# A change to a kernel

A Trainium2 kernel in raw Bass. Each change is traced through the code before it is run; then its result is given, and at the end why.

## The inputs

From the reference program:

~~~python
D_MODEL = 1024
BATCH = 1
SEQ = 256
DEPTH = 2
DEC_BATCH = 8
DEC_SEQ = 16
PAST_LEN = 512
CHUNK = 64
Q_BLOCK = 128
HEAD_DIM = 64
H_SB = 6
H_FOX = 6
H_DSA = 6
MIX_W = 6 * 64
IDX_HEADS = 4
IDX_DIM = 64
TOPK_MAX = 256
N_BRANCH = 3
D_FF = 2816
ROPE_THETA = 10000.0
EPS = 1e-6
FFN_RES = 0.5
N_MOD = 9
N_NORM = 6
SPLIT_SIZES = (3 * MIX_W, 3 * MIX_W, H_FOX, 3 * MIX_W, IDX_HEADS * IDX_DIM, IDX_DIM, IDX_HEADS, N_BRANCH * D_MODEL)
N_IN = 9 * MIX_W + H_FOX + IDX_HEADS * IDX_DIM + IDX_DIM + IDX_HEADS + N_BRANCH * D_MODEL
kernel_name = 'hybrid_streaming_sb_fox_dsa_step'
_drawn_inputs = setup_inputs
def setup_inputs(seed: int = 0) -> dict:
    key = jax.random.key(seed)
    ks = jax.random.split(key, 21)
    def nrm(k, shape):
        return jax.random.normal(k, shape, dtype=jnp.float32)
    kv_sb = (DEPTH, DEC_BATCH, PAST_LEN, H_SB, HEAD_DIM)
    kv_fox = (DEPTH, DEC_BATCH, PAST_LEN, H_FOX, HEAD_DIM)
    kv_dsa = (DEPTH, DEC_BATCH, PAST_LEN, H_DSA, HEAD_DIM)
    return {
        'x_prompt': nrm(ks[0], (BATCH, SEQ, D_MODEL)),
        'x_sample': nrm(ks[1], (DEC_BATCH, DEC_SEQ, D_MODEL)),
        'cache_sb_k': nrm(ks[2], kv_sb),
        'cache_sb_v': nrm(ks[3], kv_sb),
        'cache_fox_k': nrm(ks[4], kv_fox),
        'cache_fox_v': nrm(ks[5], kv_fox),
        'cache_fox_logf': jax.nn.log_sigmoid(1.0 + 0.5 * nrm(ks[6], (DEPTH, DEC_BATCH, PAST_LEN, H_FOX))),
        'cache_dsa_k': nrm(ks[7], kv_dsa),
        'cache_dsa_v': nrm(ks[8], kv_dsa),
        'cache_dsa_kidx': nrm(ks[9], (DEPTH, DEC_BATCH, PAST_LEN, IDX_DIM)),
        'c_prompt': nrm(ks[10], (BATCH, D_MODEL)),
        'c_sample': nrm(ks[11], (DEC_BATCH, D_MODEL)),
        'norm_g': 1.0 + 0.05 * nrm(ks[12], (DEPTH, N_NORM, D_MODEL)),
        'w_ada': nrm(ks[13], (DEPTH, D_MODEL, N_MOD * D_MODEL)) * (0.5 * D_MODEL ** -0.5),
        'b_ada': 0.02 * nrm(ks[14], (DEPTH, N_MOD * D_MODEL)),
        'ffn_w_in': nrm(ks[15], (DEPTH, 2, D_MODEL, 2 * D_FF)) * D_MODEL ** -0.5,
        'ffn_w_out': nrm(ks[16], (DEPTH, 2, D_FF, D_MODEL)) * D_FF ** -0.5,
        'w_in': nrm(ks[17], (DEPTH, D_MODEL, N_IN)) * D_MODEL ** -0.5,
        'b_forget': 1.0 + 0.1 * nrm(ks[18], (DEPTH, H_FOX)),
        'w_branch': nrm(ks[19], (DEPTH, N_BRANCH, MIX_W, D_MODEL)) * MIX_W ** -0.5,
        'w_out': nrm(ks[20], (DEPTH, D_MODEL, D_MODEL)) * D_MODEL ** -0.5,
    }
def setup_inputs(seed=0):
    import zlib
    import numpy as np
    out = dict(_drawn_inputs(seed))
    spreads = {}
    factors = {}
    for name, (base, spread) in spreads.items():
        noise = np.random.default_rng([zlib.crc32(name.encode()), seed]).standard_normal(out[name].shape)
        drawn = base * np.exp(spread * noise) if base else spread * noise
        out[name] = __import__('jax').numpy.asarray(drawn.astype(out[name].dtype))
    for name, factor in factors.items():
        out[name] = (out[name] * factor).astype(out[name].dtype)
    return out
~~~

## The kernel

This version passes the check below. Parts that the changes do not touch are left out, as marked.

~~~python
import concourse.bass as bass
from concourse import mybir
from contextlib import ExitStack, contextmanager
ALU = mybir.AluOpType
ACT = mybir.ActivationFunctionType
AXX = mybir.AxisListType.X
F32 = mybir.dt.float32
P = 128
D = 1024
KD = D // P
NPROMPT = 256
NB = 8
NT = 16
NSAMPLE = NB * NT
T = NPROMPT + NSAMPLE
TT = T // P
DEPTH = 2
PAST = 512
KEYS = PAST + NT
PC = PAST // P
NH = 6
HD = 64
NPAIR = NH // 2
MIX = NH * HD
NBR = 3
SB, FOX, DSA = range(NBR)
# ... lines 27 to 33 left out
TOPK_P = NPROMPT // 4
TOPK_S = KEYS // 4
NEG = -1e30
TAKEN = -3e38
COL_QKV = [0, 3 * MIX, 6 * MIX + NH]
COL_F = 6 * MIX
# ... lines 40 to 47 stand in the diff
U_IN = [N_ADA0, 0]
# ... lines 49 to 55 left out
UNITS = U_OUT[1] + N_OUT
# ... lines 57 to 62 stand in the diff
            return ctx.enter_context(nc.sbuf_tensor(name, [P, width], F32))
        def sem(name):
            return ctx.enter_context(nc.semaphore(name))
        X = sb("X", KD * T)[:, :].rearrange("p (k t) -> p k t", k=KD)
# ... lines 67 to 69 left out
        RING = sb("RING", 2 * 4096)
        QKT = sb("QKT", NBR * 2 * NPAIR * NPROMPT)[:, :].rearrange(
            "p (r i a t) -> p r i a t", r=NBR, i=2, a=NPAIR)
        QBLK = sb("QBLK", NBR * NPAIR * NB * 32)[:, :].rearrange(
            "p (r a b c) -> p r a b c", r=NBR, a=NPAIR, b=NB)
        OTR = sb("OT", NBR * NPAIR * T)
        OT = OTR[:, :].rearrange("p (g t) -> p g t", t=T)
# ... lines 77 to 79 left out
        MASKS = sb("MASKS", 3 * 2 * NPROMPT)[:, :].rearrange("p (r q k) -> p r q k", r=3, q=2)
        IDENT = sb("IDENT", P)
# ... lines 82 to 86 left out
        BSB = sb("BSB", KEYS)
# ... lines 88 to 92 left out
        DMB = sb("DMB", 2 * NPROMPT)[:, :].rearrange("p (q k) -> p q k", q=2)
        QC = sb("QC", 2 * 96)[:, :].rearrange("p (s c) -> p s c", s=2)
        OU = sb("OU", P)
        ST = sb("ST", 64)
# ... lines 97 to 101 left out
        def qr(off, n):
            return QR[:, off:off + n]
# ... lines 104 to 112 left out
        QK = qr(0, NBR * TT * 2 * MIX).rearrange("p (r t c) -> p r t c", r=NBR, t=TT)
        VT = qr(6912, NBR * TT * MIX).rearrange("p (r t c) -> p r t c", r=NBR, t=TT)
        QX = 10368
# ... lines 116 to 121 stand in the diff
        KI2 = OTR[:, o:o + TT * P].rearrange("p (t c) -> p t c", t=TT); o += TT * P
        KIC = OTR[:, o:o + PC * NB * HD].rearrange("p (c w) -> p c w", c=PC); o += PC * NB * HD
        assert o <= NBR * NPAIR * T
# ... lines 125 to 128 left out
        QIT = qr(o, 2 * NPROMPT).rearrange("p (a t) -> p a t", a=2); o += 2 * NPROMPT
        KITP = qr(o, NPROMPT); o += NPROMPT
        assert o <= 6912
# ... lines 132 to 143 stand in the diff
        def by_parity(ap, h, heads, width):
# ... lines 145 to 148 left out
        PS = ctx.enter_context(nc.psum_tensor("PS", [P, 8, 512], F32))
        g_s = nc.dram_tensor("scr_g_sample", (NB * NH, KEYS), F32, kind="Internal").ap()
        g_p = nc.dram_tensor("scr_g_prompt", (NH, NPROMPT), F32, kind="Internal").ap()
        m_s = nc.dram_tensor("scr_mask_sample", (NSAMPLE, KEYS), F32, kind="Internal").ap()
# ... lines 153 to 170 left out
        qk_ready, qk_free = sem("qk_ready"), sem("qk_free")
# ... lines 172 to 176 left out
        msk_ready, msk_stored = sem("msk_ready"), sem("msk_stored")
        s_ready, z_ready, e_ready = sem("ps_ready"), sem("pz_ready"), sem("pe_ready")
        p_done, pt_ready, pt_copied = sem("p_probs_ready"), sem("ppt_ready"), sem("ppt_copied")
        po_ready, po_copied = sem("ppo_ready"), sem("ppo_copied")
        k_full = [sem("k_full0"), sem("k_full1")]
        v_full = [sem("v_full0"), sem("v_full1")]
        k_used, o_ready, o_free = sem("k_used"), sem("o_ready"), sem("o_free")
        pv_ready, ou_ready = sem("pv_ready"), sem("ou_ready")
        kt_ready, kt_free = sem("kt_ready"), sem("kt_free")
# ... lines 186 to 192 stand in the diff
        block = ctx.enter_context(nc.Block())
        def settle(eng):
            eng.sem_inc(settled, 1)
        @contextmanager
        def loop(eng, start, end):
            settle(eng)
            with eng.Fori(start, end) as i:
                yield i
        def chained(eng, chain):
            n = [0]
            def begin():
                settle(eng)
                eng.sem_clear(chain)
                n[0] = 0
            def link(ins):
                n[0] += 1
                ins.then_inc(chain, 1)
                eng.wait_ge(chain, n[0])
            return begin, link
        def sample_cols(ap):
            return ap[:, :, NPROMPT:T].rearrange("p k (b t) -> p k b t", b=NB)
        @contextmanager
# ... lines 215 to 230 stand in the diff
                         t["x_prompt"].rearrange("o (t p) d -> p (o t) d", p=P)).then_inc(in_x, 16)
            sp.dma_start(qr(2048, 1024), t["x_sample"].rearrange("b t d -> (b t) d")).then_inc(in_x, 16)
# ... lines 233 to 235 left out
            sp.dma_start(IDENT[:, :], t["k_ident"]).then_inc(in_k, 16)
            sp.dma_start(ROPE, t["k_rope"]).then_inc(in_k, 16)
            sp.dma_start(BSB[0:96, :], t["k_bsb"]).then_inc(in_k, 16)
# ... lines 239 to 257 left out
            def swiglu_weights(l, f, before, beside=None):
# ... lines 259 to 283 left out
                with loop(sp, 1, 4) as mp:
                    sp.wait_ge(half_used, l * 8 + mp + 4 * f)
# ... lines 286 to 292 stand in the diff
                sp.dma_start(BF[:, :], t["b_forget"][bass.ds(l, 1), :].to_broadcast([P, NH])).then_inc(bf_full, 16)
# ... lines 294 to 337 left out
                sp.dma_start(g_s, GX[0:48, :]).then_inc(g_stored, 16)
                sp.wait_ge(g_ready, l * 2 + 2)
                sp.dma_start(g_p, RSTD[0:NH, 0:NPROMPT]).then_inc(g_stored, 16)
                def gates(g):
# ... lines 342 to 398 stand in the diff
                w = t["w_out"][l].rearrange("(k p) n -> p k n", p=P)
# ... lines 400 to 406 left out
        def _(pe):
# ... lines 408 to 411 left out
            for g in range(6):
                pe.wait_ge(xt_free, g + 1)
                for j in range(4):
                    k, tt = 4 * (g % 2) + j, g // 2
# ... lines 416 to 484 left out
            def swiglu_out(l, f):
                u = U_OUT[f]
                pe.wait_ge(gu_free, l * 44 + (22 * f + 24))
                with loop(pe, 0, 4) as mp:
                    for half in range(2):
                        full(l, u + half, mp)
                        w = ring((u + half) % 2, NFF // 2, 256)
                        for m in range(2):
                            if half == 0:
                                pe.wait_ge(y_free, l * 24 + mp * 2 + (Y_BASE[f] + m + 1))
                            for k in range(NFF // 2):
                                mm = pe.matmul(PS[:, m, 0:T], w[:, k, m * P:(m + 1) * P],
                                               HID[:, half * (NFF // 2) + k, :],
                                               start=(half == 0 and k == 0), stop=(half == 1 and k == NFF // 2 - 1))
                            if half == 1:
# ... lines 500 to 506 stand in the diff
                for a in range(N_ADA0):
# ... lines 508 to 538 left out
                def gate_tile(n, bank):
                    u = U_GATE + n // 3
                    if n % 3 == 0:
                        full(l, u)
                    if n >= 2 and bank < 4:
                        pe.wait_ge(gate_taken, l * 24 + n - 1)
                    w = ring(u % 2, KD, MIX)
                    for k in range(KD):
                        mm = pe.matmul(PS[:, bank, 0:T], w[:, k, (n % 3) * P:(n % 3 + 1) * P], H[:, k, :],
                                       start=(k == 0), stop=(k == KD - 1))
                    mm.then_inc(gate_ready, 1)
                for n in range(GATES[0]):
                    gate_tile(n, n % 2)
                pe.wait_ge(rope_done, l + 1)
# ... lines 553 to 560 stand in the diff
                            mm.then_inc(qk_ready, 1)
# ... lines 562 to 564 left out
                for tt in range(2):
                    pe.wait_ge(it_free, l * 8 + (tt + 1))
                    for a in range(2):
                        pe.transpose(PS[:, 5 + tt, a * P:(a + 1) * P], IDX[:, tt, a * P:(a + 1) * P], IDENT[:, :])
                    pe.transpose(PS[:, 5 + tt, 2 * P:3 * P], KI2[:, tt, :], IDENT[:, :]).then_inc(it_ready, 1)
# ... lines 570 to 574 left out
                pe.transpose(PS[:, 6, 0:P], KI2[:, 2, :], IDENT[:, :]).then_inc(it_ready, 1)
                pe.wait_ge(ki_full, l * 64 + 64)
                for bp in range(4):
                    pe.wait_ge(it_free, l * 8 + (5 + bp))
# ... lines 579 to 585 stand in the diff
                    for h in range(IH):
# ... lines 587 to 591 left out
                for h in range(IH):
# ... lines 593 to 599 left out
                    if h in (1, 2):
                        pe.wait_ge(relu_ready, l * 6 + 1)
# ... lines 602 to 610 stand in the diff
# ... lines 611 to 618 left out
                for it in range(6):
# ... lines 620 to 637 left out
                    for h in range(NH):
                        for kt in range(2):
                            mm = pe.matmul(PS[64 * (h % 2):64 * (h % 2) + 64, 7, (h // 2) * P:(h // 2 + 1) * P],
                                           VT[:, r, kt, h * HD:(h + 1) * HD],
                                           PTP[:, (h % 2) * NPAIR + h // 2, kt, :],
# ... lines 643 to 699 stand in the diff
# ... lines 700 to 723 left out
            for g in range(6):
                pe.wait_ge(xt_free, 6 + g + 1)
                for j in range(4):
                    k, tt = 4 * (g % 2) + j, g // 2
# ... lines 728 to 730 left out
        def _(act):
            begin, link = chained(act, ach)
# ... lines 733 to 757 left out
            def shift_prompt(l, i):
                for k in range(KD):
                    act.wait_ge(hs_ready, l * 24 + (8 * i + k + 1))
                    A(H[:, k, 0:NPROMPT], H[:, k, 0:NPROMPT], ACT.Identity, bias=MOD[:, 3 * i * KD + k, 0:1]).then_inc(h_ready, 1)
# ... lines 762 to 767 left out
            def take_y(l, i, base):
                for m in range(KD):
                    act.wait_ge(y_ready, l * 24 + (base + m + 1))
# ... lines 771 to 777 stand in the diff
# ... lines 778 to 808 left out
                def take_gate(n, bank):
                    act.wait_ge(gate_ready, l * 24 + (n + 1))
                    A(G[:, n, :], PS[:, bank, 0:T], ACT.Sigmoid).then_inc(gate_taken, 1)
                act.wait_ge(p_free, l * 30 + 33)
                for name, r, src in (("sb_k", SB, QK), ("sb_v", SB, VT), ("fox_k", FOX, QK), ("fox_v", FOX, VT),
# ... lines 814 to 819 left out
                    act.dma_start(t[f"o_{name}_p"][l].rearrange("o (t p) h d -> p (o t) (h d)", p=P),
                                  src[:, r, 0:2, cols]).then_inc(stored, 16)
                    act.dma_start(t[f"o_{name}_s"][l].rearrange("b t h d -> (b t) (h d)"), src[:, r, 2, cols]).then_inc(stored, 16)
                act.dma_start(t["o_dsa_kidx_p"][l].rearrange("o (t p) d -> p (o t) d", p=P), IDX[:, 0:2, IH * HD:IH * HD + HD]).then_inc(kidx_stored, 16)
                act.dma_start(t["o_dsa_kidx_s"][l].rearrange("b t d -> (b t) d"), IDX[:, 2, IH * HD:IH * HD + HD]).then_inc(kidx_stored, 16)
# ... lines 825 to 835 stand in the diff
                                link(A(QBLK[0:64, r, :, :, 0:NT], src[0:64], ACT.Copy))
                                A(QBLK[64:128, r, :, :, NT:2 * NT], src[64:128], ACT.Copy).then_inc(qk_free, 1)
                            n += 1
                act.wait_ge(qip_zero, l + 1)
                for tt in range(2):
                    act.wait_ge(it_ready, l * 8 + (tt + 1))
                    begin()
                    link(A(QIT[:, :, tt * P:(tt + 1) * P], PS[:, 5 + tt, 0:2 * P].rearrange("p (a t) -> p a t", a=2), ACT.Copy))
                    A(KITP[:, tt * P:(tt + 1) * P], PS[:, 5 + tt, 2 * P:3 * P], ACT.Copy).then_inc(it_free, 1)
                act.wait_ge(it_ready, l * 8 + 3)
                begin()
                for par in range(2):
                    s = slice(64 * par, 64 * par + 64)
                    for h in range(IH):
                        dst = QIP[s, h, :].rearrange("p (i c) -> p i c", c=160)[:, :, NT * par:NT * par + NT]
                        src = PS[s, 5, h * P:(h + 1) * P].rearrange("p (i z t) -> p i z t", z=2, t=NT)[:, :, par, :]
# ... lines 852 to 857 left out
                src = PS[:, 6, 0:P].rearrange("p (i z t) -> p i z t", z=2, t=NT)
# ... lines 859 to 863 left out
                for n in range(6):
# ... lines 865 to 869 left out
                    else:
                        A(RL[:, 0:KEYS].rearrange("p (s k) -> p s k", s=2), PS[:, 4 + 2 * (n % 2):6 + 2 * (n % 2), 0:264],
                          ACT.Relu, scale=1 / 16).then_inc(relu_ready, 1)
# ... lines 873 to 880 stand in the diff
                    act.wait_ge(z_ready, l * 6 + (it + 1))
                    if r == SB:
# ... lines 883 to 892 left out
                    for g in range(3):
                        act.wait_ge(pt_ready, l * 18 + (3 * it + g + 1))
                        A(PTP[:, 2 * g:2 * g + 2, :, :], PS[:, 5 + (3 * it + g) % 2, :].rearrange("p (h k q) -> p h k q", h=2, k=2),
                          ACT.Copy).then_inc(pt_copied, 1)
# ... lines 897 to 922 stand in the diff
# ... lines 923 to 927 left out
            for g in range(6):
                act.wait_ge(xt_ready, 6 + g + 1)
                k0, tt = 4 * (g % 2), g // 2
                A(qr(tt * 1024 + k0 * P, 512), PS[:, g % 2, :], ACT.Copy).then_inc(xt_free, 1)
# ... lines 932 to 936 left out
        def _(dve):
            begin, link = chained(dve, vch)
# ... lines 939 to 1038 left out
            def reverse_product(out, factors, zero):
# ... lines 1040 to 1057 stand in the diff
                V.tensor_copy(BG[:, :], PS[:, 7, 0:120]).then_inc(bg_free, 1)
# ... lines 1059 to 1085 left out
                reverse_scan(GX[0:48, 0:KEYS - 1], GS[0:48, 1:KEYS], ZERO[0:48, 1:KEYS], 0).then_inc(g_ready, 1)
                link(V.memset(RSTD[0:NH, NPROMPT - 1:NPROMPT], 0.0))
                reverse_scan(RSTD[0:NH, 0:NPROMPT - 1], VAR[0:NH, 1:NPROMPT], ZERO[0:NH, 1:NPROMPT], 0).then_inc(g_ready, 1)
                dve.wait_ge(g_stored, l * 32 + 32)
                for tt in range(TT):
# ... lines 1091 to 1097 stand in the diff
                    link(V.tensor_copy(QI2[:, :, z * HD:(z + 1) * HD], IDX[:, 2, 0:IH * HD].rearrange("p (h d) -> p h d", h=IH)))
                dve.sem_inc(dup_ready, 1)
                V.memset(QIP, 0.0).then_inc(qip_zero, 1)
                for qt in range(2):
# ... lines 1102 to 1106 left out
                    for h in range(1, IH):
                        ins = V.scalar_tensor_tensor(out=ISC[:, 0:256], in0=by_parity(RL, h, IH, 256), scalar=w[:, h:h + 1],
                                                     in1=ISC[:, 0:256], op0=ALU.mult, op1=ALU.add)
# ... lines 1110 to 1116 stand in the diff
                begin()
# ... lines 1118 to 1131 stand in the diff
                    r, qt = it // 2, it % 2
                    begin()
# ... lines 1134 to 1136 left out
                    for z in range(2):
                        S = PS[:, 2 * z:2 * z + 2, :].rearrange("p b (h k) -> p (b h) k", h=2)[:, 0:NPAIR, :]
                        bias = (MASKS[:, 0, qt, :], None, DMB[:, qt, :])[r]
                        bias = GB[:, z::2, :] if r == FOX else bias[:, None, :].to_broadcast([P, NPAIR, NPROMPT])
# ... lines 1141 to 1144 left out
                    if r == SB:
# ... lines 1146 to 1149 left out
                        V.tensor_tensor(EP[:, :, 0:NPROMPT - 1], EP[:, :, 0:NPROMPT - 1], ZP[:, :, 0:NPROMPT - 1],
                                        ALU.mult).then_inc(p_done, 1)
                        dve.wait_ge(p_done, l * 6 + (it + 1))
                    else:
# ... lines 1154 to 1156 left out
                        link(V.reciprocal(ST[:, 16:16 + NH], ST[:, 8:8 + NH]))
# ... lines 1158 to 1223 stand in the diff
                        dve.wait_ge(br_ready, l * 24 + m * 3 + (n + 1))
                        g = G[:, m + n * KD, :]
                        dst = MG[:, m, :] if n == 0 else MGT
                        V.tensor_tensor(dst, PS[:, n, 0:T], g, ALU.mult).then_inc(br_free, 1)
# ... lines 1228 to 1278 left out
~~~

## The check

Each version is built for the chip and then run in the instruction-level simulator with its race detector on. The run must end, and the outputs must be finite and agree with the reference within bounds. A version can fail by a data race, a semaphore race, a deadlock, NaN or inf, wrong values, a read of memory that it has not written, or a refusal by the build. The simulator fills memory that was never written with NaN and refuses most reads of bytes that still belong to an earlier tile.

## Change 1, to the kernel above

~~~diff
--- before.py
+++ after.py
@@ -40,8 +40,10 @@
 COL_IDX = 9 * MIX + NH
 NIDX = IH * HD + HD + IH
 COL_GATE = COL_IDX + NIDX
-GATES = [6, 8, 9, 16]
-GATE_AT = [16, 18, 20, 21, 22, 23, 24]
+GATES = [6, 8, 9]
+GATE_AT = [9, 10, 11, 12, 13, 14, 15]
+GATE_STEP = {s: GATE_AT[6] + s for s in range(9)}
+ROUND_STEP = {s: 2 for s in range(8)}
 N_IN, N_OUT, N_PROJ, N_GATE, N_BRANCH, N_WOUT = 11, 8, 10, 8, 4, 2
 N_ADA = 18
 N_ADA0 = 6
@@ -57,6 +59,7 @@
 assert UNITS % 2 == 0
 Y_BASE = [0, 2 * KD, KD]
 NSTEP = NB * NBR
+assert TOPK_P % 8 == 0 and TOPK_S // 8 == 2 * NB
 def program(nc, t):
     with ExitStack() as ctx:
         def sb(name, width):
@@ -116,6 +119,9 @@
         GS, GX, LFC = qr(QX, KEYS), qr(QX + KEYS, KEYS), qr(QX + 2 * KEYS, PC * 48)
         RT = qr(QX, 2304)
         RL, ISC, WK = qr(QX, 1024), qr(QX + 1024, KEYS), qr(QX + 1024 + KEYS, KEYS)
+        KNT = [RING[:, 3072:4096], RING[:, 7168:8192]]
+        KNT = [KNT[r // 2][:, (r % 2) * MIX:(r % 2 + 1) * MIX].rearrange("p (a t) -> p a t", a=NPAIR) for r in range(NBR)]
+        WKS = RING[:, 7168 + MIX:7168 + MIX + KEYS]
         M8 = ST[:, 56:64]
         IDX = OTR[:, 0:TT * NIDX].rearrange("p (t c) -> p t c", t=TT)
         o = TT * NIDX
@@ -132,12 +138,13 @@
         ZP, EP, LP = (qr(i * 1536, 1536).rearrange("p (h k) -> p h k", h=NH) for i in range(3))
         PTP = qr(3 * 1536, 1536).rearrange("p (h k q) -> p h k q", h=NH, k=2)
         GB = qr(QX, 1536).rearrange("p (h k) -> p h k", h=NH)
-        KC = qr(0, 3840).rearrange("p (s c w) -> p s c w", s=2, c=PC + 1)
-        VC = qr(3840, 3840).rearrange("p (s c w) -> p s c w", s=2, c=PC + 1)
-        KT = qr(7680, NPAIR * KEYS).rearrange("p (a k) -> p a k", a=NPAIR)
-        o = 7680 + NPAIR * KEYS
-        ZS, ES0, ES1, LS, BFX, BDX = (qr(o + i * KEYS, KEYS) for i in range(6))
+        KC = qr(0, 3072).rearrange("p (s c w) -> p s c w", s=2, c=PC)
+        VC = qr(3072, 3840).rearrange("p (s c w) -> p s c w", s=2, c=PC + 1)
+        KT = qr(6912, NPAIR * KEYS).rearrange("p (a k) -> p a k", a=NPAIR)
+        o = 6912 + NPAIR * KEYS
+        ZS, ES0, ES1, LS, BX0, BX1 = (qr(o + i * KEYS, KEYS) for i in range(6))
         ES = (ES0, ES1)
+        BX = (BX0, BX1)
         PTS = qr(o + 6 * KEYS, 480).rearrange("p (c q) -> p c q", q=96)
         o += 6 * KEYS + 480
         assert o <= 12960
@@ -186,7 +193,7 @@
         qc_ready, ss_ready, zs_ready, es_ready = sem("qc_ready"), sem("ss_ready"), sem("zs_ready"), sem("es_ready")
         ps_ready = sem("sprobs_ready")
         st_ready, st_copied = sem("st_ready"), sem("st_copied")
-        bfx_full, bdx_full = sem("bfx_full"), sem("bdx_full")
+        bx_full = [sem("bx_full0"), sem("bx_full1")]
         gate_ready, gate_taken = sem("gate_ready"), sem("gate_taken")
         br_ready, br_free, mg_ready = sem("br_ready"), sem("br_free"), sem("mg_ready")
         out_ready, out_stored = sem("out_ready"), sem("out_stored")
@@ -215,16 +222,6 @@
         def by_two(eng, start, end):
             with loop(eng, start // 2, end // 2) as half:
                 yield half * 2
-        def sweep(eng, step):
-            step(0, 0)
-            step(0, 1)
-            with by_two(eng, 0, NB - 2) as b0:
-                for j in range(2, 8):
-                    step(b0, j)
-            for j in range(2, 6):
-                step(NB - 2, j)
-        def has(b0, j):
-            return not isinstance(b0, int) or 0 <= b0 * NBR + j < NSTEP
         @block.sync
         def _(sp):
             sp.dma_start(qr(0, 2048).rearrange("p (t d) -> p t d", t=2),
@@ -286,7 +283,7 @@
                     load(u, ffn_out(l, f, u, mp, 0))
                     sp.wait_ge(y_ready, l * 24 + mp * 2 + Y_BASE[f])
                     load(u + 1, ffn_out(l, f, u + 1, mp, 1))
-            with sp.Fori(0, DEPTH) as l:
+            for l in range(DEPTH):
                 sp.wait_ge(bg_free, l + 1)
                 sp.dma_start(BGR[0:72, :], t["b_ada"][l].rearrange("(m p) -> m p", p=P)).then_inc(bg_full, 16)
                 sp.dma_start(BGR[72:120, :], t["norm_g"][l].rearrange("n (k p) -> (n k) p", p=P)).then_inc(bg_full, 16)
@@ -342,57 +339,61 @@
                     u = U_GATE + g
                     sp.wait_ge(gate_ready, l * 24 + 3 * (g - 1))
                     load(u, by_k(u, w, COL_GATE + g * MIX, MIX))
-                for g in range(2, 7):
+                for g in range(2, 4):
                     gates(g)
                 sp.wait_ge(g_stored, l * 32 + 32)
                 sp.wait_ge(is_done, l + 1)
                 sp.dma_start(GB, g_p.rearrange("(o h) k -> o h k", o=1).to_broadcast([P, NH, NPROMPT])).then_inc(gb_full, 16)
-                sp.wait_ge(msk_ready, l * 3 + 3)
-                sp.dma_start(m_s, WK).then_inc(msk_stored, 16)
-                gates(7)
+                gates(4)
                 sp.wait_ge(stored, l * 208 + 208)
                 settle(sp)
                 sp.wait_ge(po_copied, l * 6 + 6)
-                sp.wait_ge(msk_stored, l * 16 + 16)
                 settle(sp)
-                def load_keys(b0, j):
-                    b, r = b0 + j // 3, j % 3
-                    st = l * NSTEP + b0 * 3 + j
+                def load_keys(s):
+                    r, b = divmod(s, NB)
                     ck = t[("cache_sb_k", "cache_fox_k", "cache_dsa_k")[r]]
-                    nk = t[("o_sb_k_s", "o_fox_k_s", "o_dsa_k_s")[r]]
-                    sp.wait_ge(k_used, st + 1)
+                    sp.wait_ge(k_used, l * NSTEP + s + 1)
                     settle(sp)
-                    sp.dma_start(KC[:, j % 2, 0:PC, :],
-                                 ck[l, b].rearrange("(c p) h d -> p c (h d)", p=P)).then_inc(k_full[j % 2], 16)
-                    sp.dma_start(KC[0:NT, j % 2, PC, :], nk[l, b].rearrange("t h d -> t (h d)")).then_inc(k_full[j % 2], 16)
+                    sp.dma_start(KC[:, s % 2, :, :],
+                                 ck[l, b].rearrange("(c p) h d -> p c (h d)", p=P)).then_inc(k_full[s % 2], 16)
                     if r != SB:
-                        sp.wait_ge(zs_ready, st)
+                        sp.wait_ge(zs_ready, l * NSTEP + s + 1)
                         settle(sp)
                     for h in range(NH):
                         if r == FOX:
-                            sp.dma_start(BFX[h * NT:(h + 1) * NT, :],
-                                         g_s[bass.ds(b * NH + h, 1), :].to_broadcast([NT, KEYS])).then_inc(bfx_full, 16)
+                            sp.dma_start(BX[s % 2][h * NT:(h + 1) * NT, :],
+                                         g_s[b * NH + h:b * NH + h + 1, :].to_broadcast([NT, KEYS])).then_inc(bx_full[s % 2], 16)
                         if r == DSA:
-                            sp.dma_start(BDX[h * NT:(h + 1) * NT, :],
-                                         m_s[bass.ds(b * NT, NT), :]).then_inc(bdx_full, 16)
-                def load_step(b0, j):
-                    b, r = b0 + j // 3, j % 3
-                    if has(b0, j + 1):
-                        load_keys(b0, j + 1)
+                            sp.dma_start(BX[s % 2][h * NT:(h + 1) * NT, :],
+                                         m_s[b * NT:(b + 1) * NT, :]).then_inc(bx_full[s % 2], 16)
+                def load_step(s):
+                    r, b = divmod(s, NB)
+                    if s + 1 == 2 * NB:
+                        sp.wait_ge(msk_stored, l * 16 + 16)
+                        settle(sp)
+                    if s + 1 < NSTEP:
+                        load_keys(s + 1)
                     cv = t[("cache_sb_v", "cache_fox_v", "cache_dsa_v")[r]]
                     nv = t[("o_sb_v_s", "o_fox_v_s", "o_dsa_v_s")[r]]
-                    sp.wait_ge(pv_ready, l * NSTEP + b0 * 3 + (j + 1))
+                    sp.wait_ge(pv_ready, l * NSTEP + s + 1)
                     settle(sp)
-                    sp.dma_start(VC[:, j % 2, 0:PC, :],
-                                 cv[l, b].rearrange("(c p) h d -> p c (h d)", p=P)).then_inc(v_full[j % 2], 16)
-                    sp.dma_start(VC[0:NT, j % 2, PC, :], nv[l, b].rearrange("t h d -> t (h d)")).then_inc(v_full[j % 2], 16)
-                load_keys(0, 0)
-                sweep(sp, load_step)
+                    sp.dma_start(VC[:, s % 2, 0:PC, :],
+                                 cv[l, b].rearrange("(c p) h d -> p c (h d)", p=P)).then_inc(v_full[s % 2], 16)
+                    sp.dma_start(VC[0:NT, s % 2, PC, :], nv[l, b].rearrange("t h d -> t (h d)")).then_inc(v_full[s % 2], 16)
+                load_keys(0)
+                for s in range(NSTEP):
+                    load_step(s)
+                    if s in GATE_STEP and GATE_STEP[s] % 3 == 0 and GATE_STEP[s] // 3 + 1 < N_GATE and s:
+                        gates(GATE_STEP[s] // 3 + 1)
+                    if s == NB:
+                        sp.wait_ge(msk_ready, l * 3 + 3)
+                        sp.dma_start(m_s, WKS).then_inc(msk_stored, 16)
                 w = t["w_branch"][l].rearrange("n (k p) d -> p (n k) d", p=P)
                 for i in range(N_BRANCH):
                     u = U_BRANCH + i
                     if i < 2:
                         sp.wait_ge(gate_ready, l * 24 + 21 + 3 * i)
+                        sp.wait_ge(msk_stored, l * 16 + 16)
                     else:
                         sp.wait_ge(br_ready, l * 24 + 6 * (i - 1))
                     load(u, by_k(u, w, i * 256, 256, k=9))
@@ -500,7 +501,7 @@
                                 mm.then_inc(y_ready, 1)
                         if half == 0:
                             mm.then_inc(half_used, 1)
-            with pe.Fori(0, DEPTH) as l:
+            for l in range(DEPTH):
                 mean_square(l, 0)
                 pe.wait_ge(bg_full, l * 32 + 32)
                 pe.transpose(PS[:, 7, 0:120], BGR[0:120, :], IDENT[0:120, 0:120]).then_inc(bg_ready, 1)
@@ -553,8 +554,8 @@
                 n = 0
                 for r in range(NBR):
                     for tt in range(TT):
-                        for i in range(2 if tt < 2 else 1):
-                            pe.wait_ge(qk_free, l * 15 + (n + 1))
+                        for i in range(2):
+                            pe.wait_ge(qk_free, l * 18 + (n + 1))
                             for a in range(NPAIR):
                                 mm = pe.transpose(PS[:, 3 + n % 2, a * P:(a + 1) * P],
                                                   QK[:, r, tt, i * MIX + a * P:i * MIX + (a + 1) * P], IDENT[:, :])
@@ -579,7 +580,7 @@
                     for c in range(PC):
                         mm = pe.transpose(PS[:, 5 + bp % 2, c * P:(c + 1) * P], KIC[:, c, bp * P:(bp + 1) * P], IDENT[:, :])
                     mm.then_inc(it_ready, 1)
-                pe.wait_ge(qk_free, l * 15 + 17)
+                pe.wait_ge(qk_free, l * 18 + 20)
                 pe.wait_ge(gate_taken, l * 24 + GATES[0])
                 pe.wait_ge(it_free, l * 8 + 4)
                 for qt in range(2):
@@ -602,9 +603,7 @@
                         for n in range(GATES[h - 1], GATES[h]):
                             gate_tile(n, n % 2)
                 pe.wait_ge(relu_ready, l * 6 + 6)
-                for n in range(GATES[2], GATES[3]):
-                    gate_tile(n, n % 2)
-                pe.wait_ge(gate_taken, l * 24 + GATES[3])
+                pe.wait_ge(gate_taken, l * 24 + GATES[2])
                 def prompt_scores(it):
                     r, qt = it // 2, it % 2
                     if it:
@@ -643,57 +642,65 @@
                                            start=(kt == 0), stop=(kt == 1))
                     mm.then_inc(po_ready, 1)
                 pe.wait_ge(po_copied, l * 6 + 6)
-                def turn(b0, j):
-                    s = j % 2
-                    pe.wait_ge(k_full[s], l * (NSTEP * 16) + b0 * 48 + 32 * (j // 2 + 1))
-                    pe.wait_ge(kt_free, l * NSTEP + b0 * 3 + (j + 1))
+                def turn(s):
+                    pe.wait_ge(k_full[s % 2], l * (NSTEP * 8) + 16 * (s // 2 + 1))
+                    pe.wait_ge(kt_free, l * NSTEP + s + 1)
                     for a in range(NPAIR):
                         for c in range(PC):
-                            pe.transpose(PS[:, a, c * P:(c + 1) * P], KC[:, s, c, a * P:(a + 1) * P], IDENT[:, :])
-                    for a in range(NPAIR):
-                        mm = pe.transpose(PS[:, 3, a * NT:(a + 1) * NT], KC[0:NT, s, PC, a * P:(a + 1) * P], IDENT[0:NT, 0:NT])
+                            mm = pe.transpose(PS[:, a, c * P:(c + 1) * P], KC[:, s % 2, c, a * P:(a + 1) * P], IDENT[:, :])
                     mm.then_inc(kt_ready, 1)
-                def output(b0, j):
-                    pe.wait_ge(ou_ready, l * NSTEP + b0 * 3 + (j + 2))
+                def output(s):
+                    pe.wait_ge(ou_ready, l * NSTEP + s + 2)
                     settle(pe)
                     pe.transpose(PS[:, 7, P:P + 96], OU[0:96, :], IDENT[0:96, 0:96]).then_inc(o_ready, 1)
-                def probs_and_values(b0, j):
-                    st = l * NSTEP + b0 * 3 + j
-                    pe.wait_ge(ps_ready, st + 1)
+                def turn_probs(s):
+                    if s < NB:
+                        pe.wait_ge(ps_ready, l * NB + s + 1)
+                    else:
+                        pe.wait_ge(es_ready, l * NSTEP + s + 1)
+                    pe.wait_ge(st_copied, l * NSTEP + s)
                     for c in range(PC):
-                        pe.transpose(PS[:, 6, c * 96:(c + 1) * 96], ES[j % 2][0:96, c * P:(c + 1) * P], IDENT[0:96, 0:96])
-                    pe.transpose(PS[0:NT, 6, 384:480], ES[j % 2][0:96, PAST:KEYS], IDENT[0:96, 0:96]).then_inc(st_ready, 1)
-                    pe.wait_ge(v_full[j % 2], l * (NSTEP * 16) + b0 * 48 + 32 * (j // 2 + 1))
-                    pe.wait_ge(ou_ready, st + 1)
-                    pe.wait_ge(o_free, st + 1)
-                    pe.wait_ge(st_copied, st + 1)
+                        pe.transpose(PS[:, 6, c * 96:(c + 1) * 96], ES[s % 2][0:96, c * P:(c + 1) * P], IDENT[0:96, 0:96])
+                    pe.transpose(PS[0:NT, 6, 384:480], ES[s % 2][0:96, PAST:KEYS], IDENT[0:96, 0:96]).then_inc(st_ready, 1)
+                def values(s):
+                    pe.wait_ge(v_full[s % 2], l * (NSTEP * 16) + 32 * (s // 2 + 1))
+                    pe.wait_ge(ou_ready, l * NSTEP + s + 1)
+                    pe.wait_ge(o_free, l * NSTEP + s + 1)
+                    pe.wait_ge(st_copied, l * NSTEP + s + 1)
                     for c in range(PC + 1):
                         n = P if c < PC else NT
                         for a in range(NPAIR):
                             mm = pe.matmul(PS[32 * a:32 * a + 32, 7, 0:P], PTS[0:n, c, a * 32:(a + 1) * 32],
-                                           VC[0:n, j % 2, c, a * P:(a + 1) * P], start=(c == 0), stop=(c == PC))
+                                           VC[0:n, s % 2, c, a * P:(a + 1) * P], start=(c == 0), stop=(c == PC))
                     mm.then_inc(pv_ready, 1)
-                def step(b0, j):
-                    st = l * NSTEP + b0 * 3 + j
-                    pe.wait_ge(kt_free, st + 2)
-                    pe.wait_ge(qc_ready, st + 1)
-                    pe.wait_ge(zs_ready, st + 2)
+                def step(s):
+                    pe.wait_ge(kt_free, l * NSTEP + s + 2)
+                    pe.wait_ge(qc_ready, l * NSTEP + s + 1)
+                    pe.wait_ge(zs_ready, l * NSTEP + s + 2)
                     for half in range(2):
                         for a in range(NPAIR):
-                            mm = pe.matmul(PS[32 * a:32 * a + 32, 4 + half, 0:264], QC[:, j % 2, a * 32:(a + 1) * 32],
+                            mm = pe.matmul(PS[32 * a:32 * a + 32, 4 + half, 0:264], QC[:, s % 2, a * 32:(a + 1) * 32],
                                            KT[:, a, half * 264:(half + 1) * 264], start=True, stop=True)
                     mm.then_inc(ss_ready, 1)
-                    if has(b0, j + 1):
-                        turn(b0, j + 1)
-                    if has(b0, j - 2):
-                        output(b0, j - 2)
-                    if has(b0, j - 1):
-                        probs_and_values(b0, j - 1)
-                turn(0, 0)
-                sweep(pe, step)
-                output(NB - 2, 4)
-                probs_and_values(NB - 2, 5)
-                output(NB - 2, 5)
+                    if s + 1 < NSTEP:
+                        turn(s + 1)
+                    if s >= 1:
+                        turn_probs(s - 1)
+                    if s in GATE_STEP:
+                        n = GATE_STEP[s]
+                        pe.wait_ge(gate_taken, l * 24 + n)
+                        gate_tile(n, 3)
+                    if s >= 2:
+                        output(s - 2)
+                    if s >= 1:
+                        values(s - 1)
+                turn(0)
+                for s in range(NSTEP):
+                    step(s)
+                output(NSTEP - 2)
+                turn_probs(NSTEP - 1)
+                values(NSTEP - 1)
+                output(NSTEP - 1)
                 pe.wait_ge(o_free, l * 24 + 24 + 1)
                 for i in range(N_BRANCH):
                     full(l, U_BRANCH + i)
@@ -771,7 +778,7 @@
                     A(SQ[:, m, :], PS[:, m % 2, 0:T], ACT.Square).then_inc(sq_ready, 1)
                     A(Y[:, m, 0:NPROMPT], PS[:, m % 2, 0:NPROMPT], ACT.Identity, scale=MOD[:, (3 * i + 2) * KD + m, 0:1])
                     A(Y[:, m, NPROMPT:T], PS[:, m % 2, NPROMPT:T], ACT.Copy).then_inc(y_free, 1)
-            with act.Fori(0, DEPTH) as l:
+            for l in range(DEPTH):
                 squares_of_x(l, 0)
                 rstd(l, 0)
                 act.wait_ge(coef_ready, l * 2 + 1)
@@ -825,11 +832,13 @@
                 n = 0
                 for r in range(NBR):
                     for tt in range(TT):
-                        for i in range(2 if tt < 2 else 1):
-                            act.wait_ge(qk_ready, l * 15 + (n + 1))
+                        for i in range(2):
+                            act.wait_ge(qk_ready, l * 18 + (n + 1))
                             src = PS[:, 3 + n % 2, 0:MIX].rearrange("p (a t) -> p a t", a=NPAIR)
                             if tt < 2:
                                 A(QKT[:, r, i, :, tt * P:(tt + 1) * P], src, ACT.Copy).then_inc(qk_free, 1)
+                            elif i:
+                                A(KNT[r], src, ACT.Copy).then_inc(qk_free, 1)
                             else:
                                 src = src.rearrange("p a (b t) -> p a b t", b=NB)
                                 begin()
@@ -873,8 +882,6 @@
                     if n in (1, 2):
                         for g in range(GATES[n - 1], GATES[n]):
                             take_gate(g, g % 2)
-                for n in range(GATES[2], GATES[3]):
-                    take_gate(n, n % 2)
                 for it in range(6):
                     r = it // 2
                     begin()
@@ -897,26 +904,31 @@
                     act.wait_ge(po_ready, l * 6 + (it + 1))
                     A(OT[:, 3 * r:3 * r + 3, (it % 2) * P:(it % 2 + 1) * P],
                       PS[:, 7, 0:MIX].rearrange("p (a q) -> p a q", a=NPAIR), ACT.Copy).then_inc(po_copied, 1)
-                def turned_keys(b0, j):
-                    act.wait_ge(kt_ready, l * NSTEP + b0 * 3 + (j + 1))
+                def turned_keys(s):
+                    r, b = divmod(s, NB)
+                    act.wait_ge(kt_ready, l * NSTEP + s + 1)
                     act.sem_inc(k_used, 1)
                     link(A(KT[:, :, 0:PAST], PS[:, 0:NPAIR, :], ACT.Copy))
-                    A(KT[:, :, PAST:KEYS], PS[:, 3, 0:NPAIR * NT].rearrange("p (a t) -> p a t", a=NPAIR), ACT.Copy).then_inc(kt_free, 1)
-                def step(b0, j):
-                    st = l * NSTEP + b0 * 3 + j
-                    e = ES[j % 2]
+                    A(KT[:, :, PAST:KEYS], KNT[r][:, :, b * NT:(b + 1) * NT], ACT.Copy).then_inc(kt_free, 1)
+                def step(s):
+                    e = ES[s % 2]
+                    p = s % 2
                     begin()
-                    if has(b0, j + 1):
-                        turned_keys(b0, j + 1)
-                    act.wait_ge(zs_ready, st + 3)
-                    if j % 3 == SB:
+                    if s + 1 < NSTEP:
+                        turned_keys(s + 1)
+                    act.wait_ge(zs_ready, l * NSTEP + s + 3)
+                    if s < NB:
                         link(A(LS[0:96, :], ZS[0:96, :], ACT.Sigmoid, scale=-1.0))
                         A(e[0:96, :], ZS[0:96, :], ACT.Sigmoid).then_inc(es_ready, 1)
                     else:
-                        A(e[0:96, :], ZS[0:96, :], ACT.Exp, bias=ST[0:96, 0:1], accum_out=ST[0:96, 8:9]).then_inc(es_ready, 1)
-                begin()
-                turned_keys(0, 0)
-                sweep(act, step)
+                        A(e[0:96, :], ZS[0:96, :], ACT.Exp, bias=ST[0:96, p:p + 1],
+                          accum_out=ST[0:96, 8 + p:9 + p]).then_inc(es_ready, 1)
+                    if s in GATE_STEP:
+                        take_gate(GATE_STEP[s], 3)
+                begin()
+                turned_keys(0)
+                for s in range(NSTEP):
+                    step(s)
                 take_y(l, 1, Y_BASE[2])
                 rstd(l, 3)
                 squares_of_x(l, 2)
@@ -1040,18 +1052,12 @@
                 return V.tensor_tensor_scan(out[:, ::-1], factors[:, ::-1], zero[:, ::-1], 1.0, ALU.mult, ALU.add)
             def reverse_scan(out, terms, more, n):
                 return V.tensor_tensor_scan(out[:, ::-1], terms[:, ::-1], more[:, ::-1], 0.0, ALU.add, ALU.add)
-            def choose(keys, rounds, rest):
+            def choose(keys, rounds):
                 w = WK[:, 0:keys]
-                with loop(dve, 0, rounds) as _:
-                    begin()
+                for _ in range(rounds):
                     link(V.max(M8, w))
                     link(V.match_replace(w, M8, w, TAKEN))
-                begin()
-                if rest:
-                    link(V.max(M8, w))
-                    link(V.memset(M8[:, rest:8], TAKEN))
-                    link(V.match_replace(w, M8, w, TAKEN))
-            with dve.Fori(0, DEPTH) as l:
+            for l in range(DEPTH):
                 sums(l, 0)
                 begin()
                 dve.wait_ge(bg_ready, l + 1)
@@ -1091,7 +1097,7 @@
                     rotate(QK[:, DSA, tt, :], 2 * NH, tt)
                     rotate(IDX[:, tt, 0:5 * HD], 5, tt)
                 dve.sem_inc(rope_done, 1)
-                dve.wait_ge(qk_free, l * 15 + 17)
+                dve.wait_ge(qk_free, l * 18 + 20)
                 dve.wait_ge(stored, l * 208 + 208)
                 for z in range(2):
                     link(V.tensor_copy(KI2[:, :, z * HD:(z + 1) * HD], IDX[:, :, IH * HD:(IH + 1) * HD]))
@@ -1110,7 +1116,7 @@
                         link(ins)
                     dve.sem_inc(relu_free, 1)
                     link(V.tensor_tensor(WK[:, 0:256], ISC[:, 0:256], MASKS[:, 2, qt, :], ALU.add))
-                    choose(NPROMPT, TOPK_P // 8, TOPK_P % 8)
+                    choose(NPROMPT, TOPK_P // 8)
                     V.tensor_scalar(DMB[:, qt, :], WK[:, 0:256], TAKEN / 2, NEG, ALU.is_gt, ALU.mult).then_inc(msk_ready, 1)
                     dve.wait_ge(msk_ready, l * 3 + (qt + 1))
                 w = IDX[:, 2, (IH + 1) * HD:]
@@ -1118,14 +1124,11 @@
                 for h in range(IH):
                     dve.wait_ge(relu_ready, l * 6 + (3 + h))
                     if h == 0:
-                        link(V.tensor_scalar(WK, RL[:, 0:KEYS], w[:, 0:1], None, ALU.mult))
+                        link(V.tensor_scalar(WKS, RL[:, 0:KEYS], w[:, 0:1], None, ALU.mult))
                     else:
-                        link(V.scalar_tensor_tensor(out=WK, in0=RL[:, 0:KEYS], scalar=w[:, h:h + 1], in1=WK,
+                        link(V.scalar_tensor_tensor(out=WKS, in0=RL[:, 0:KEYS], scalar=w[:, h:h + 1], in1=WKS,
                                                     op0=ALU.mult, op1=ALU.add))
                     dve.sem_inc(relu_free, 1)
-                choose(KEYS, TOPK_S // 8, TOPK_S % 8)
-                V.tensor_scalar(WK, WK, TAKEN / 2, NEG, ALU.is_gt, ALU.mult).then_inc(msk_ready, 1)
-                dve.wait_ge(msk_ready, l * 3 + 3)
                 dve.wait_ge(kidx_stored, l * 32 + 32)
                 dve.sem_inc(is_done, 1)
                 for it in range(6):
@@ -1158,66 +1161,82 @@
                         V.tensor_tensor(EP, EP, ST[:, 16:16 + NH][..., None].to_broadcast([P, NH, NPROMPT]), ALU.mult).then_inc(p_done, 1)
                         dve.wait_ge(p_done, l * 6 + (it + 1))
                 dve.wait_ge(po_copied, l * 6 + 6)
-                dve.wait_ge(gate_taken, l * 24 + 24)
-                def output(b0, j):
-                    b, r = b0 + j // 3, j % 3
-                    dve.wait_ge(o_ready, l * NSTEP + b0 * 3 + (j + 1))
+                def output(s):
+                    r, b = divmod(s, NB)
+                    dve.wait_ge(o_ready, l * NSTEP + s + 1)
                     src = PS[:, 7, P:P + 96].rearrange("p (a c) -> p a c", a=NPAIR)
-                    o = OT[:, 3 * r:3 * r + 3, bass.ds(b * NT + NPROMPT, NT)]
+                    o = OT[:, 3 * r:3 * r + 3, b * NT + NPROMPT:(b + 1) * NT + NPROMPT]
                     V.tensor_copy(o[0:64], src[0:64, :, 0:NT])
                     V.tensor_copy(o[64:128], src[64:128, :, NT:2 * NT]).then_inc(o_free, 1)
-                def turned_probs(b0, j):
-                    dve.wait_ge(st_ready, l * NSTEP + b0 * 3 + (j + 1))
+                def turned_probs(s):
+                    dve.wait_ge(st_ready, l * NSTEP + s + 1)
                     V.tensor_copy(PTS[:, 0:PC, :], PS[:, 6, 0:384].rearrange("p (c q) -> p c q", q=96))
                     V.tensor_copy(PTS[0:NT, PC, :], PS[0:NT, 6, 384:480]).then_inc(st_copied, 1)
-                def output_rows(b0, j):
-                    dve.wait_ge(pv_ready, l * NSTEP + b0 * 3 + (j + 3))
-                    V.tensor_copy(OU[0:96, :], PS[0:96, 7, 0:P]).then_inc(ou_ready, 1)
-                def queries(b0, j):
-                    b, r = b0 + j // 3, j % 3
-                    V.tensor_copy(QC[:, j % 2, :].rearrange("p (a c) -> p a c", a=NPAIR), QBLK[:, r, :, b, :]).then_inc(qc_ready, 1)
-                def step(b0, j):
-                    b, r = b0 + j // 3, j % 3
-                    st = l * NSTEP + b0 * 3 + j
-                    e = ES[j % 2]
+                def output_rows(s):
+                    p = s % 2
+                    dve.wait_ge(pv_ready, l * NSTEP + s + 3)
+                    if s < NB:
+                        V.tensor_copy(OU[0:96, :], PS[0:96, 7, 0:P]).then_inc(ou_ready, 1)
+                    else:
+                        link(V.reciprocal(ST[0:96, 16 + p:17 + p], ST[0:96, 8 + p:9 + p]))
+                        V.tensor_scalar(OU[0:96, :], PS[0:96, 7, 0:P], ST[0:96, 16 + p:17 + p], None, ALU.mult).then_inc(ou_ready, 1)
+                def queries(s):
+                    r, b = divmod(s, NB)
+                    V.tensor_copy(QC[:, s % 2, :].rearrange("p (a c) -> p a c", a=NPAIR), QBLK[:, r, :, b, :]).then_inc(qc_ready, 1)
+                def choose_some(first, n):
+                    for i in range(first, first + n):
+                        link(V.max(M8, WKS))
+                        if i == TOPK_S // 8:
+                            link(V.memset(M8[:, TOPK_S % 8:8], TAKEN))
+                        link(V.match_replace(WKS, M8, WKS, TAKEN))
+                def step(s):
+                    r = s // NB
+                    e = ES[s % 2]
+                    p = s % 2
                     begin()
-                    dve.wait_ge(ss_ready, st + 1)
-                    if r == FOX:
-                        dve.wait_ge(bfx_full, l * (NB * 96) + b * 96 + 96)
-                    if r == DSA:
-                        dve.wait_ge(bdx_full, l * (NB * 96) + b * 96 + 96)
-                    bias = (BSB, BFX, BDX)[r][0:96, :].rearrange("p (s k) -> p s k", s=2)
+                    dve.wait_ge(ss_ready, l * NSTEP + s + 1)
+                    if r != SB:
+                        dve.wait_ge(bx_full[s % 2], l * (NB * 96) + ((s - NB) // 2 + 1) * 96)
+                    bias = (BSB if r == SB else BX[s % 2])[0:96, :].rearrange("p (s k) -> p s k", s=2)
                     link(V.scalar_tensor_tensor(out=ZS[0:96, :].rearrange("p (s k) -> p s k", s=2), in0=PS[0:96, 4:6, 0:264],
                                                 scalar=SCALE, in1=bias, op0=ALU.mult, op1=ALU.add))
                     if r == FOX:
                         link(V.tensor_tensor(ZS[0:96, PAST:KEYS], ZS[0:96, PAST:KEYS], MFOX[0:96, :], ALU.add))
                     if r != SB:
-                        link(V.tensor_reduce(ST[0:96, 0:1], ZS[0:96, :], AXX, ALU.max, negate=True))
+                        link(V.tensor_reduce(ST[0:96, p:p + 1], ZS[0:96, :], AXX, ALU.max, negate=True))
                     dve.sem_inc(zs_ready, 1)
-                    if has(b0, j + 1):
-                        queries(b0, j + 1)
-                    if has(b0, j - 2):
-                        output(b0, j - 2)
-                    if has(b0, j - 1):
-                        turned_probs(b0, j - 1)
-                    dve.wait_ge(es_ready, st + 1)
+                    if s + 1 < NSTEP:
+                        queries(s + 1)
+                    if s >= 1:
+                        turned_probs(s - 1)
                     if r == SB:
+                        dve.wait_ge(es_ready, l * NSTEP + s + 1)
                         link(reverse_product(ZS[0:96, 0:KEYS - 1], LS[0:96, 1:KEYS], ZERO[0:96, 1:KEYS]))
                         V.tensor_tensor(e[0:96, 0:KEYS - 1], e[0:96, 0:KEYS - 1], ZS[0:96, 0:KEYS - 1], ALU.mult).then_inc(ps_ready, 1)
+                    if s in ROUND_STEP:
+                        choose_some(2 * s, ROUND_STEP[s])
+                    if s == NB:
+                        choose_some(2 * NB, 1)
+                        V.tensor_scalar(WKS, WKS, TAKEN / 2, NEG, ALU.is_gt, ALU.mult).then_inc(msk_ready, 1)
+                    if s >= 2:
+                        output(s - 2)
+                    if s >= 1:
+                        output_rows(s - 1)
+                    if r == SB:
+                        dve.wait_ge(ps_ready, l * NB + s + 1)
                     else:
-                        link(V.reciprocal(ST[0:96, 16:17], ST[0:96, 8:9]))
-                        V.tensor_scalar(e[0:96, :], e[0:96, :], ST[0:96, 16:17], None, ALU.mult).then_inc(ps_ready, 1)
-                    if has(b0, j - 1):
-                        output_rows(b0, j - 1)
-                    dve.wait_ge(ps_ready, st + 1)
-                begin()
-                queries(0, 0)
-                sweep(dve, step)
-                output(NB - 2, 4)
-                turned_probs(NB - 2, 5)
-                output_rows(NB - 2, 5)
-                output(NB - 2, 5)
+                        dve.wait_ge(es_ready, l * NSTEP + s + 1)
+                begin()
+                queries(0)
+                for s in range(NSTEP):
+                    step(s)
+                begin()
+                output(NSTEP - 2)
+                turned_probs(NSTEP - 1)
+                output_rows(NSTEP - 1)
+                output(NSTEP - 1)
                 dve.wait_ge(o_free, l * 24 + 25)
+                dve.wait_ge(gate_taken, l * 24 + 24)
                 with loop(dve, 0, KD) as m:
                     begin()
                     for n in range(NBR):
~~~

### Trace

1. Hunks in order.
- Constants: `GATES = [6, 8, 9]`, `GATE_AT = [9..15]`, and new `GATE_STEP` (step s to tile 15+s, s 0..8) and `ROUND_STEP`. An assert on TOPK is added.
- Layout: `KNT` and `WKS` alias RING tails. KC becomes 3072 wide and VC and KT move. BFX/BDX become BX0/BX1, with `bx_full` as a pair.
- `sweep` and `has` are removed, and the layer loops become Python loops.
- SP: gate loads, mask store, key/value loads in (r, b) order, and a `msk_stored` wait before branch loads.
- PE: 18 groups of query/key transposes. The post-index gate tiles go; the turn has no new keys; gate tiles 15..23 run in bank 3 during sample steps.
- ACT: copy to KNT, KT tail taken from KNT, ST columns by parity, `take_gate` in steps.
- DVE: choose unrolled, sample scores into WKS, rounds spread over steps 0..8, normalisation moved to `output_rows`.

2. RING tails. KNT[0] is 3072:3456, KNT[1] is 3456:3840, KNT[2] is 7168:7552 and WKS is 7552:8080. The slots are 4096 wide. Gate units fill KD*MIX = 3072 columns and branch units 9*256 = 2304, so neither reaches a tail. `w_out` can, but it comes after the branches, and the first two branch loads now wait on `msk_stored`. The tails are disjoint from the loads made while they are live.

3. QR space. KC is 2*4*384 = 3072 and VC is 2*5*384 = 3840, so KT starts at 6912. KT is 3*528 = 1584, six rows of 528 are 3168 and PTS is 480, for a total of 12144. `assert o <= 12960` holds.

4. qk counts. There are 3*3*2 = 18 `qk_free` increments per layer. PE waits `l * 18 + (n + 1)` over banks 3 and 4. The old final wait of 15+2 implies two priming increments, so 18+2 = 20 is right at both waits. KNT[r] is [P,3,128], matching `src`, and the slice b*16:(b+1)*16 gives [P,3,16] for `KT[:, :, PAST:KEYS]`. ACT writes it and ACT reads it much later, behind `kt_ready`. Nothing is wrong here.

5. Top-k rounds. TOPK_P = 64 gives 8 rounds. TOPK_S = 132 gives 16 full rounds plus 4. Steps 0..7 do rounds 2s and 2s+1. Step 8 does round 16, with M8[4:8] set to TAKEN. `msk_ready` reaches l*3+3, then SP stores `m_s`. Step 16's loads follow `msk_stored` in `load_step(15)`. The counts agree.

6. BX double buffering. Loading step s overwrites the BX slot read at s-2. `zs_ready` ≥ s+1 with two primed means s-1 completions, i.e. steps 0..s-2. Per layer each parity gets 8 steps of 6*16 = 96, or 768 = NB*96. DVE waits ((s-8)//2+1)*96: 96 at s = 8 and s = 9, 192 at s = 10. Those counts match.

7. ES and ST reuse. `turned_probs(s)` in DVE step s+1 waits `st_ready` before DVE can finish zs of s+2, which ACT needs before rewriting ES[s%2]. `output_rows(s-1)` reads ST[8+p] in step s, before zs of s+1 lets ACT overwrite that column. Both are ordered by `zs_ready`.

8. Gate tiles against gate units. `gate_tile` uses `u = U_GATE + n // 3` and calls `full(l, u)` when `n % 3 == 0`. Tiles 0..8 use units 0..2. With `GATE_AT` = 9..15 the six prompt iterations have tiles 9..14, in units 3 and 4 (the lines that use `GATE_AT` are left out). Sample steps 0..8 take tiles 15..23: unit 5 at s = 0, unit 6 at s = 3, unit 7 at s = 6. Is each of these units loaded?

9. Loads on SP. The old code had `for g in range(2, 7): gates(g)` and later `gates(7)`, that is 2..7; units 0 and 1 must come from the left-out lines before. The new code has `for g in range(2, 4): gates(g)`, so 2 and 3, then `gates(4)`. The only other call is in the step loop: `GATE_STEP[s] % 3 == 0 and GATE_STEP[s] // 3 + 1 < N_GATE and s`.
- s = 0: tile 15 would give gates(6), but `and s` is false.
- s = 3: tile 18 gives gates(7).
- s = 6: tile 21 gives 8, not below 8.
So no call exists for g = 5 or g = 6. The hunk is contiguous from the body of `gates` through the branch loads, so no left-out line sits between.

10. Could something else satisfy `full(l, U_GATE + 5)`? The body of `full` is left out; it is called before each unit's first use, and the ring alternates by `u % 2`. The next load into the same slot is gates(7), issued after `load_step(3)` behind `gate_ready` ≥ l*24+18, which needs tiles 15..17. Those are the very tiles that need unit 5. Branch loads come after the whole step loop. No load can arrive to release it.

11. Run step 0. PE does scores for step 0 and turn(1), skips `turn_probs`, waits `gate_taken` ≥ 15 (tiles 0..14 taken), then enters `gate_tile(15, 3)`, where `15 % 3 == 0` and it waits at `full(l, U_GATE + 5)`. PE never reaches step 1, so `ss_ready` for step 1 never comes and DVE stops at `dve.wait_ge(ss_ready, ...)` in step 1. ACT stops in `take_gate(15, 3)` on `gate_ready` ≥ 16.

12. SP meanwhile. `load_step(0)` and `load_step(1)` pass on the primed `pv_ready`. `load_step(2)` needs `pv_ready` ≥ 3, so `values(0)`, which PE runs in step 1. SP stops there and does not even reach gates(7). All four engines are blocked, in layer 0, on every schedule.

13. Remaining places. Bank 3 is free of key transposes in the new `turn`, so gate tiles there clash with nothing printed; `gate_taken` separates successive tiles. `ps_ready` now counts NB per layer, matching `l * NB + s + 1`.

14. Weighing: the memory moves, qk counts, mask rounds and bias buffers all close. The missing loads of gate units 5 and 6 do not. The forecast is a hang at the first sample step, where PE waits for unit 5's ring load that SP never issues. It is certain on every schedule, as long as `full` waits for the unit's own load, and is met before any output of the sample phase.

Verdict before the run: it deadlocks (chance of passing: 4 in 100).

### Result

The version deadlocked.

~~~text
DeadlockException: Deadlock detected!
simulate(): machine quiescent with 7 timeline(s) still parked — deadlock:
  Core 0: SP waits for PE, PE waits for SP.
  The program has branches, so an instruction said to be still to come may never run.
  Core 0: SP is stuck at I-305 (EventSemaphore, just before kernel.py:380): pv_ready (Sem185) is 2 and must be >= 3. PE I-3100 (Matmult, kernel.py:673) would add 1, but comes 60 instructions after I-3033, where PE is stuck; 47 more instructions would add to it.
  Core 0: PE is stuck at I-3033 (EventSemaphore, just before kernel.py:548): slot_full0 (Sem113) is 640 and must be >= 672. SP I-316 (DMACopy, kernel.py:240) would add 16, but comes 8 instructions after I-305, where SP is stuck; 61 more instructions would add to it.
  Core 0: PL is stuck at I-12980 (EventSemaphore): barrier_Pool_Activation_PE_DVE_SP_gather (Sem96) is 0 and must be >= 4. SP I-12977 (Drain) would add 1, but comes 692 instructions after I-305, where SP is stuck; 3 more instructions would add to it.
  Core 0: DVE is stuck at I-10782 (TensorScalarPtr, kernel.py:1201): ss_ready (Sem190) is 1 and must be >= 2. PE I-3050 (Matmult, kernel.py:682) would add 1, but comes 15 instructions after I-3033, where PE is stuck; 46 more instructions would add to it.
  Core 0: ACT is stuck at I-8856 (Activation, kernel.py:818): gate_ready (Sem198) is 15 and must be >= 16. PE I-3041 (Matmult, kernel.py:548) would add 1, but comes 8 instructions after I-3033, where PE is stuck; 32 more instructions would add to it.
~~~

## Trying a fix

Steps 9 to 12 found this. PE's line has slot_full0 (Sem113) at 640 where 672 is needed, 32 short, and ACT's has gate_ready at 15: `gate_tile(15, 3)` awaits gate unit 5. SP's line is pv_ready at 2, not 3. A repair must load units 5 and 6 before step 0.

~~~diff
--- before.py
+++ after.py
@@ -345,5 +345,6 @@
                 sp.wait_ge(is_done, l + 1)
                 sp.dma_start(GB, g_p.rearrange("(o h) k -> o h k", o=1).to_broadcast([P, NH, NPROMPT])).then_inc(gb_full, 16)
-                gates(4)
+                for g in range(4, 7):
+                    gates(g)
                 sp.wait_ge(stored, l * 208 + 208)
                 settle(sp)
~~~

The waits inside gates(5) and gates(6) are `gate_ready` 12 and 15, met by prompt tiles 9 to 14, whose last unit is 4. Unit 7 still follows tile 17 at step 3, so all eight units load in order. Each is 3072 columns wide, below KNT and WKS. SP holds nothing the prompt still needs behind these waits, likely. The risk is a race or a value fault in the sample steps that the hang hid. Chance of passing: 84 in 100.

The patched version passed the check.

The run confirms that loading units 5 and 6 ends the hang, and the sample steps pass; the patched version was not run on a chip. The patch cures the fault and keeps the spread gate tiles. "A repair must load units 5 and 6 before step 0" is too strong: tile 18, at step 3, opens unit 6, so the step loop could load it after step 0. Unit 5 could be loaded after `load_step(0)` or `load_step(1)` too, since SP passes both without `values(0)`. That nothing in the prompt waits behind these loads rested on left-out lines.

## Why change 1 failed

The rule comes from the code and the message: a wait can end only if enough increments can be issued without anything that the waiter does after that wait.

Before the change, `for g in range(2, 7): gates(g)` and the later `gates(7)` named every unit from 2 to 7 outright, ahead of the sample steps. After it no call names 5 or 6, and the call for 7 waits for tiles 15 to 17, which PE computes only after its wait for unit 5.

A chip would hang too (not run): the Trainium skill's page on debugging hangs lists unsatisfiable semaphore waits as a cause.

The trace in hindsight. The forecast was right. Step 9 decided it by listing every printed `gates` call and finding none for 5 and 6; steps 11 and 12 then placed the four engines at the waits the message prints.

Step 8 rested on left-out lines for tiles 9..14, and gate_ready standing at 15 bears it out. Step 10 and the closing condition rested on the unseen body of `full`. The message shows a count on the slot, and the next increment to it sits behind SP's own wait, so the conclusion holds. Step 12's primed `pv_ready` agrees with the value 2. The first run stopped at the first sample steps and left the memory and bias steps untested; the patched version ran through them and passed, though no run tested those hunks alone.

To carry over. When loads into a ring are moved from a plain loop to a schedule keyed on step numbers, list each unit index the consumer waits for and find the one call that loads it, including the first index and any excluded by a condition. Then check that no such load sits behind a wait that its consumer satisfies only after using that load; a wait met by the consumer's earlier work, such as `gate_ready` 12 before unit 5, is sound.
